# A change to a kernel

A Trainium2 kernel in Tile. Each change is traced through the code before it is run; then its result is given, and at the end why.

## The inputs

From the reference program:

~~~python
D_MODEL = 1024
BATCH = 1
SEQ = 512
DEPTH = 1
CTX_LEN = 256
GRID_W = 64
N_MOD = 6
EPS = 1e-6
LRU_WIDTH = 1024
LRU_BLOCKS = 8
LRU_BLOCK = LRU_WIDTH // LRU_BLOCKS
CONV_WIDTH = 4
CONV_LEFT = 2
LRU_C = 8.0
HG_HEADS = 8
HG_DK = 128
HG_DV = 128
HG_QK_WIDTH = HG_HEADS * HG_DK
HG_V_WIDTH = HG_HEADS * HG_DV
HG_CHUNK = 64
N_EXPERTS = 32
TOP_K = 4
D_FF = 1024
SWIGLU_LIMIT = 7.0
SWIGLU_ALPHA = 1.702
MOE_BLOCK = 128
IN_SIZES = (LRU_WIDTH, LRU_WIDTH, HG_QK_WIDTH, HG_QK_WIDTH, HG_QK_WIDTH, HG_V_WIDTH, HG_V_WIDTH, D_MODEL, D_MODEL)
IN_COLS = sum(IN_SIZES)
kernel_name = "hybrid_rglru_hgrn2_moe_dit_block"
_first_inputs = setup_inputs
_narrow_inputs = setup_inputs
~~~

The reference program's inputs, by name, type and shape:

~~~text
x: float32 [1, 512, 1024]
c: float32 [1, 1024]
ctx: float32 [1, 256, 1024]
c_ctx: float32 [1024]
ada_w: float32 [1, 1024, 6144]
ada_b: float32 [1, 6144]
norm1_g: float32 [1, 1024]
norm2_g: float32 [1, 1024]
w_in: float32 [1, 1024, 9216]
lru_conv_w: float32 [1, 4, 1024]
lru_conv_b: float32 [1, 1024]
lru_wa: float32 [1, 2, 8, 128, 128]
lru_ba: float32 [1, 2, 8, 128]
lru_wx: float32 [1, 2, 8, 128, 128]
lru_bx: float32 [1, 2, 8, 128]
lru_lam: float32 [1, 2, 1024]
hg_lb_logits: float32 [2, 1024]
hg_norm_g: float32 [1, 128]
w_branch_a: float32 [1, 1024, 1024]
w_branch_b: float32 [1, 1024, 1024]
w_out: float32 [1, 1024, 1024]
router_w: float32 [1, 1024, 32]
router_b: float32 [1, 32]
moe_w1: float32 [1, 32, 1024, 2048]
moe_b1: float32 [1, 32, 2048]
moe_w2: float32 [1, 32, 1024, 1024]
moe_b2: float32 [1, 32, 1024]
final_g: float32 [1024]
~~~

## The kernel

This version passes the check below. Parts that the changes do not touch are left out, as marked.

~~~python
from contextlib import ExitStack
import concourse.bass as bass
import concourse.tile as tile
from concourse import mybir
from concourse.masks import make_identity
F32 = mybir.dt.float32
F32R = mybir.dt.float32r
BF16 = mybir.dt.bfloat16
I32 = mybir.dt.int32
U8 = mybir.dt.uint8
AF = mybir.ActivationFunctionType
OP = mybir.AluOpType
AX = mybir.AxisListType
PSUM = bass.MemoryType.PSUM
P = 128
D = 1024
KT = D // P
T = 512
TT = T // P
C = 256
CT = C // P
H = 8
E = 32
EPS = 1e-6
GELU_C = 0.7978845608028654
TRASH = 4 * T
def body(ctx, tc, a, out, dbg):
    nc = tc.nc
    V, S, G, PE = nc.vector, nc.scalar, nc.gpsimd, nc.tensor
    def pool(stack, name, bufs=1, **kw):
        return stack.enter_context(tc.tile_pool(name=name, bufs=bufs, reuse_waits="tile", **kw))
    cst = pool(ctx, "cst")
    ident = cst.tile([P, P], F32, name="ident")
    make_identity(nc, ident)
    ones = cst.tile([P, P], F32, name="ones")
    V.memset(ones, 1.0)
    epsc = cst.tile([P, 1], F32, name="epsc")
    V.memset(epsc, EPS)
    vecT = cst.tile([P, P], F32, name="vecT")
    sT = cst.tile([P, KT, 2], F32, name="sT")
    mod01 = cst.tile([P, 2, KT, 2], F32, name="mod01")
    scA = cst.tile([P, KT, 2], F32, name="scA")
    ngh = cst.tile([P, 1], F32, name="ngh")
    lbT = cst.tile([P, H], F32, name="lbT")
    omT = cst.tile([P, H], F32, name="omT")
    c2T = cst.tile([P, H], F32, name="c2T")
    lp = cst.tile([P, 16], F32, name="lp")
    ln = cst.tile([P, 16], F32, name="ln")
    bah = cst.tile([P, 32], F32, name="bah")
    def newton_rstd(st, r, var, n):
        q = st.tile([P, n], F32, name="nr_q", bufs=2)
        S.activation(q, var, AF.Sqrt)
        V.reciprocal(r, q)
        V.tensor_mul(q, r, r)
        V.tensor_mul(q, q, var)
        V.tensor_scalar(q, q, -0.5, 1.5, op0=OP.mult, op1=OP.add)
        V.tensor_mul(r, r, q)
# ... lines 58 to 62 left out
    def bank(p=None, name="aux"):
        return (p or psB).tile([P, 512], F32, name=name)
    ybp = pool(yst, "ybp")
    yb = ybp.tile([P, KT, T], F32, name="yb")
    hst = ExitStack()
    hp = pool(hst, "hp", side="right")
    hT = [hp.tile([P, KT, T], F32R, name=f"hT{i}") for i in range(2)]
    hcT = [hp.tile([P, KT, C], F32R, name=f"hcT{i}") for i in range(2)]
    mrow = {}
    with ExitStack() as st:
        s1 = pool(st, "s1")
        vec = s1.tile([P, P], F32, name="vec")
# ... lines 75 to 86 left out
        abias = s1.tile([1, 2 * D], F32, name="abias")
        S.dma_start(abias, a["ada_b"][:, 0:2 * D])
        xt = [s1.tile([P, D], F32, name=f"xt{t}") for t in range(TT + CT)]
# ... lines 90 to 93 left out
        for half in range(2):
            for k in range(KT):
                aw[half, k] = s1.tile([P, 2, 512], F32, name="aw", bufs=8)
# ... lines 97 to 103 left out
        th = s1.tile([P, 16], F32, name="th16")
# ... lines 105 to 109 left out
        e2 = s1.tile([P, 2, H], F32, name="e2")
        lg = vecT[:, 112:128].rearrange("p (l g) -> p l g", l=2)
        mx = s1.tile([P, H], F32, name="mx")
# ... lines 113 to 120 left out
        z = s1.tile([P, 16], F32, name="z16")
        ss = s1.tile([P, 16], F32, name="ss16")
        lam = vecT[:, 64:80]
        S.activation(z, lam, AF.Abs)
        S.activation(z, z, AF.Exp, scale=-1.0 / 64)
        for _ in range(6):
# ... lines 127 to 137 left out
        V.scalar_tensor_tensor(lp, lp, 2.0, z, op0=OP.mult, op1=OP.add)
        V.tensor_scalar_mul(lp, lp, 4.0)
        V.tensor_scalar_mul(ln, lp, -1.0)
        ssq = s1.tile([P, TT + CT], F32, name="ssq")
        rst = s1.tile([P, TT + CT], F32, name="rst")
        junk = s1.tile([P, D], F32, name="junk")
        xT = s1.tile([P, KT, T], F32, name="xT")
        cT = s1.tile([P, KT, C], F32, name="cT")
# ... lines 146 to 160 left out
        for half in range(2):
# ... lines 162 to 171 left out
            mr = s1.tile([P, 256], F32, name="mr", bufs=2)
# ... lines 173 to 185 left out
            for s, (src, dst, n) in enumerate(((xT, hT, T), (cT, hcT, C))):
                for k in range(half * 4, half * 4 + 4):
                    A_, B_ = scA[:, k, s:s + 1], mod01[:, 0, k, s:s + 1]
# ... lines 189 to 197 left out
    def wpiece(src, shape=None, dst=None, bufs=4):
        raw = wp.tile([P, 512], F32, name="w_raw", bufs=4)
        nc.sync.dma_start(raw if shape is None else raw.rearrange("p (s c) -> p s c", s=shape), src)
        hi = (dst or wp).tile([P, 512], F32R, name="w_hi", bufs=bufs)
        lo = (dst or wp).tile([P, 512], F32R, name="w_lo", bufs=bufs)
        S.copy(hi, raw)
        V.tensor_sub(lo, raw, hi.bitcast(F32))
        return hi, lo
    def mm3(acc, l, r, first, last):
        for i, (x, y) in enumerate(((l[0], r[0]), (l[0], r[1]), (l[1], r[0]))):
            PE.matmul(acc, x, y, start=first and i == 0, stop=last and i == 2)
    w_in = a["w_in"][0].rearrange("r (s c) -> r s c", c=D)
    def project(cols, act, n=4, ctx_cols=0, tform=False, shape=None):
        accs = [bank(psA, "acc") for _ in range(n)]
        caccs = [bank() for _ in range(CT)] if ctx_cols else []
        for k in range(KT):
            w = wpiece(cols(k), shape)
            f, l = k == 0, k == KT - 1
            for c in range(n):
                cs = slice(c * P, (c + 1) * P)
                if tform:
                    mm3(accs[c], [h[:, k, cs] for h in act], w, f, l)
                else:
                    mm3(accs[c], [x[:, cs] for x in w], [h[:, k, :] for h in act], f, l)
            for c in range(len(caccs)):
                mm3(caccs[c], [h[:, k, c * P:(c + 1) * P] for h in hcT], w, f, l)
        return accs, caccs
    def win(s, c0):
        return lambda k: w_in[k * P:(k + 1) * P, s, c0:c0 + 512]
    with ExitStack() as st:
        hg = pool(st, "hg")
        v = hg.tile([P, TT, D], F32, name="v")
        vc = hg.tile([P, CT, D], F32, name="vc")
        bm = [hg.tile([P, T], F32, name=f"bm{d}") for d in range(2)]
        tri = [hg.tile([P, P], U8, name=f"tri{d}") for d in range(2)]
        trn = [hg.tile([P, P], F32, name=f"trn{d}") for d in range(2)]
        sb = [[hg.tile([P, T], F32, name=f"sb{d}{i}") for i in range(2)] for d in range(2)]
        lbb = hg.tile([P, D], F32, name="lbb")
        c2b = hg.tile([P, D], F32, name="c2b")
        with ExitStack() as s2:
            lt = pool(s2, "lt")
            for d in range(2):
                V.memset(bm[d], 1.0)
                V.memset(bm[d].rearrange("p (b c) -> p b c", c=P)[:, :, (0, P - 1)[d]:(0, P - 1)[d] + 1], 0.0)
                tf = lt.tile([P, P], F32, name="tf")
                G.affine_select(out=tf, in_=ones, pattern=[[(1, -1)[d], P]], base=0,
                                channel_multiplier=(-1, 1)[d], compare_op=OP.is_ge, fill=0.0)
                V.tensor_copy(tri[d], tf)
                G.affine_select(out=trn[d], in_=ones, pattern=[[(-1, 1)[d], P]], base=0,
                                channel_multiplier=(1, -1)[d], compare_op=OP.is_gt, fill=0.0)
                for i in range(2):
                    V.memset(sb[d][i], 0.0)
            l2 = lt.tile([P, 2, D], F32, name="l2")
            nc.gpsimd.dma_start(l2, a["hg_lb_logits"][None, :, :].to_broadcast([P, 2, D]))
            mxb = lt.tile([P, D], F32, name="mxb")
            V.tensor_max(mxb, l2[:, 0], l2[:, 1])
            V.tensor_sub(l2, l2, mxb[:, None, :].to_broadcast([P, 2, D]))
            S.activation(l2, l2, AF.Exp)
            V.tensor_add(mxb, l2[:, 0], l2[:, 1])
# ... lines 257 to 259 left out
        with ExitStack() as s2:
            l3 = pool(s2, "l3")
            ab = l3.tile([1, 4 * D], F32, name="ab")
            S.dma_start(ab, a["ada_b"][:, 2 * D:])
            for i in range(2):
                pm = bank(psA, "acc")
                for k in range(KT):
                    w = l3.tile([P, 2 * D], F32, name="aw2", bufs=2)
                    S.dma_start(w, a["ada_w"][0, k * P:(k + 1) * P, (2 + 2 * i) * D:(4 + 2 * i) * D])
                    for j in range(4):
                        o_ = pm[32 * j:32 * j + 1, :]
                        if k == 0:
                            PE.matmul(o_, ones[0:1, 0:1], ab[:, i * 2 * D + j * 512:][:, :512], start=True, stop=False,
                                      tile_position=(0, 32 * j))
                        PE.matmul(o_, sT[:, k, 0:1], w[:, j * 512:(j + 1) * 512], start=False, stop=k == KT - 1,
                                  tile_position=(0, 32 * j))
                mrow[i] = cst.tile([P, 512], F32, name=f"mrow{i}")
                for j in range(4):
                    (S.copy if j % 2 else V.tensor_copy)(mrow[i][32 * j:32 * j + 1, :], pm[32 * j:32 * j + 1, :])
        hw = pool(st, "hw", 2)
        for half in range(2):
            cs = slice(half * 512, half * 512 + 512)
            accs, caccs = project(win(5, half * 512), hT, ctx_cols=512, tform=True)
            for t in range(TT):
                (S.copy if t % 2 else V.tensor_copy)(v[:, t, cs], accs[t])
            for t in range(CT):
                (S.copy if t % 2 else V.tensor_copy)(vc[:, t, cs], caccs[t])
        sbi = [0, 0]
        reach = (((0, 64), (32, 64), (64, 128), (96, 128)), ((0, 32), (0, 64), (64, 96), (64, 128)))
        def head(p, hh, u, k, q2, sg, S0):
            h = 2 * p + hh
            o = bank(name="aux")
            hcols = slice(h * P, (h + 1) * P)
            first = True
            for d in range(2):
                c = 2 * d + hh
                rv = slice(None, None, -1) if d else slice(None)
                lf, kh, qh = u[:, c, :], k[:, c, :], q2[:, hh, :]
                gb = hw.tile([P, T], F32, name="gb")
                V.tensor_tensor_scan(gb[:, rv], bm[d][:, rv], lf[:, rv], 0.0, op0=OP.mult, op1=OP.add)
                g8 = gb.rearrange("p (c t) -> p c t", t=64)
                g4 = gb.rearrange("p (b t) -> p b t", t=P)
                mid, bnd, end = (31, 63, 127) if d == 0 else (32, 64, 0)
                f0, f1 = (0, 1) if d == 0 else (1, 0)
                Bt = hw.tile([P, T], F32, name="Bt")
                At = hw.tile([P, T], F32, name="At")
                Ot = hw.tile([P, TT, 2, 64], F32, name="Ot")
                Kt = hw.tile([P, T], F32, name="Kt")
                Gt = hw.tile([P, T], F32, name="Gt")
                eg = hw.tile([P, TT], F32, name="eg")
                b8 = lambda t: t.rearrange("p (c t) -> p c t", t=64)
                b4 = lambda t: t.rearrange("p (b t) -> p b t", t=P)
                V.tensor_sub(b8(Bt), g8, g8[:, :, mid:mid + 1].to_broadcast([P, 8, 64]))
                S.activation(At, Bt, AF.Exp)
                S.activation(Bt, Bt, AF.Exp, scale=-1.0)
                V.scalar_tensor_tensor(At, At, 0.5, qh, op0=OP.mult, op1=OP.mult)
                V.tensor_mul(Bt, Bt, kh)
                o4 = Ot.rearrange("p b c t -> p b (c t)")
                V.tensor_sub(o4, g4, g4[:, :, bnd:bnd + 1].to_broadcast([P, TT, P]))
                S.activation(Ot[:, :, f0, :], Ot[:, :, f0, :], AF.Exp, scale=-1.0)
                S.activation(Ot[:, :, f1, :], Ot[:, :, f1, :], AF.Exp)
                q4, k4 = (x.rearrange("p (b c t) -> p b c t", c=2, t=64) for x in (qh, kh))
                V.tensor_mul(Ot[:, :, f0, :], Ot[:, :, f0, :], k4[:, :, f0, :])
                V.scalar_tensor_tensor(Ot[:, :, f1, :], Ot[:, :, f1, :], 0.5, q4[:, :, f1, :], op0=OP.mult, op1=OP.mult)
                V.tensor_sub(b4(Kt), g4[:, :, end:end + 1].to_broadcast([P, TT, P]), g4)
                S.activation(Kt, Kt, AF.Exp)
                V.tensor_mul(Kt, Kt, kh)
# ... lines 327 to 330 left out
                for b in range(TT):
                    c0 = b * P
                    for j in range(4):
                        s0 = slice(c0 + 32 * j, c0 + 32 * j + 32)
                        t0, t1 = reach[d][j]
                        PE.matmul(sc[32 * j:32 * j + 32, c0 + t0:c0 + t1], Bt[:, s0], At[:, c0 + t0:c0 + t1],
                                  start=True, stop=True, tile_position=(0, 32 * j))
                    PE.matmul(sc[64 * f0:64 * f0 + 64, c0 + 64 * f1:c0 + 64 * f1 + 64], Ot[:, b, f0, :], Ot[:, b, f1, :],
# ... lines 339 to 353 left out
                kt = hw.tile([P, 3 * P], F32, name="kt")
# ... lines 355 to 359 left out
                for i, b in enumerate(order):
# ... lines 361 to 364 left out
                    if i < 3:
                        sn = hw.tile([P, P], F32, name="sn", bufs=4)
                        V.scalar_tensor_tensor(sn, st_, eg[:, b:b + 1], up[:, i * P:(i + 1) * P], op0=OP.mult, op1=OP.add)
                        st_ = sn
            sq = hw.tile([P, T], F32, name="sq")
# ... lines 370 to 376 left out
            if "o" in dbg:
                od = hw.tile([P, T], F32, name="od")
                V.tensor_copy(od, o)
                nc.sync.dma_start(dbg["o"][:, h, :], od)
        for p in range(H // 2):
            accs, caccs = project(lambda k: w_in[k * P:(k + 1) * P, 3:5, p * 256:p * 256 + 256], hT, ctx_cols=512, shape=2)
            u = hg.tile([P, 4, T], F32, name="u")
            kk = hg.tile([P, 4, T], F32, name="kk")
# ... lines 385 to 392 left out
            uc = hg.tile([P, CT, 512], F32, name="uc")
            kc = hg.tile([P, CT, 512], F32, name="kc")
# ... lines 395 to 420 left out
            S0 = hg.tile([P, 4, P], F32, name="S0")
# ... lines 422 to 425 left out
            q2 = hg.tile([P, 2, T], F32, name="q2")
            sg = hg.tile([P, 2, T], F32, name="sg")
# ... lines 428 to 436 left out
    ya = yap.tile([P, KT, T], F32, name="ya")
    mp = pool(yst, "mp")
    thm = [mp.tile([P, KT, T], F32, name=f"thm{i}") for i in range(2)]
    with ExitStack() as st:
        rg = pool(st, "rg")
        W = C + T
        us = []
        for half in range(2):
            accs, caccs = project(win(0, half * 512), hT, ctx_cols=512)
            axc = rg.tile([P, CT, 512], F32, name="axc")
            for t in range(CT):
                (S.copy if t % 2 else V.tensor_copy)(axc[:, t, :], caccs[t])
            for c in range(4):
# ... lines 450 to 453 left out
                u = rg.tile([P, W], F32, name="ru", bufs=8)
# ... lines 455 to 463 left out
        def lru(g):
            u = us[g]
            wg = rg.tile([P, 2, 2, P], F32, name="wg", bufs=2)
            for i, n in enumerate(("lru_wa", "lru_wx")):
                nc.sync.dma_start(wg[:, i], a[n][0, :, g].rearrange("d i j -> i d j"))
            rt = rg.tile([P, 2, W], F32, name="rt")
            it = rg.tile([P, 2, W], F32, name="it")
            mt = rg.tile([P, 2, W], F32, name="mt")
            for d in range(2):
# ... lines 473 to 485 left out
                a2 = rg.tile([P, W], F32, name="a2")
# ... lines 487 to 489 left out
            hs = rg.tile([P, 2, W], F32, name="hs")
# ... lines 491 to 499 left out
            V.tensor_add(ya[:, g, :], hs[:, 0, C:], hs[:, 1, C:])
        def merge_gate(i, half):
            accs, _ = project(win(7 + i, half * 512), hT)
            for c in range(4):
                S.activation(thm[i][:, half * 4 + c, :], accs[c], AF.Tanh, scale=0.5)
        def branch_gate(half):
            accs, _ = project(win(1, half * 512), hT)
            for c in range(4):
                g = half * 4 + c
                x = accs[c]
                t1 = rg.tile([P, T], F32, name="ge1", bufs=2)
                S.activation(t1, x, AF.Square)
                V.tensor_scalar(t1, t1, GELU_C * 0.044715, GELU_C, op0=OP.mult, op1=OP.add)
                V.tensor_mul(t1, t1, x)
                S.activation(t1, t1, AF.Tanh)
                V.scalar_tensor_tensor(t1, t1, 1.0, x, op0=OP.add, op1=OP.mult)
                V.scalar_tensor_tensor(ya[:, g, :], t1, 0.5, ya[:, g, :], op0=OP.mult, op1=OP.mult)
# ... lines 517 to 526 left out
    mg = [op_.tile([P, KT, T], F32R, name=f"mg{i}") for i in range(2)]
    with ExitStack() as st:
        bp = pool(st, "bp")
        yz = []
        for i, y in enumerate((yb, ya)):
            hi = bp.tile([P, KT, T], F32R, name=f"yh{i}")
            lo = bp.tile([P, KT, T], F32R, name=f"yl{i}")
            for k in range(KT):
                S.copy(hi[:, k, :], y[:, k, :])
                V.tensor_sub(lo[:, k, :], y[:, k, :], hi[:, k, :].bitcast(F32))
            yz.append((hi, lo))
        for half in range(2):
            for i, (w, th) in enumerate((("w_branch_b", thm[1]), ("w_branch_a", thm[0]))):
                accs, _ = project(lambda k: a[w][0, k * P:(k + 1) * P, half * 512:half * 512 + 512], yz[i])
                for c in range(4):
                    j = half * 4 + c
                    V.scalar_tensor_tensor(th[:, j, :], th[:, j, :], 1.0, accs[c], op0=OP.add, op1=OP.mult)
                    if i:
                        V.tensor_add(th[:, j, :], th[:, j, :], thm[1][:, j, :])
                        S.copy(mg[0][:, j, :], th[:, j, :])
                        V.tensor_sub(mg[1][:, j, :], th[:, j, :], mg[0][:, j, :].bitcast(F32))
    if "mg" in dbg:
        nc.sync.dma_start(dbg["mg"], thm[0])
    yst.close()
    mo = pool(ctx, "mo")
    base = mo.tile([P, TT, D], F32, name="base")
    hp3 = [mo.tile([P, TT, D], BF16, name=f"hp{i}") for i in range(3)]
    m5b = mo.tile([P, D], F32, name="m5b")
    L = mo.tile([P, TT, E], F32, name="L")
    Gd = mo.tile([P, TT, E], F32, name="Gd")
    info = mo.tile([P, TT, E, 6], BF16, name="info")
    pos = mo.tile([P, TT, E], F32, name="pos")
    cnt = mo.tile([1, E], I32, name="cnt")
    b1p = mo.tile([96, 2 * D], BF16, name="b1p")
    sel = mo.tile([96, E], BF16, name="sel")
    acc = tc.dram_tile([TRASH + P, 256], F32, name="acc")
    def split3(dst, src, tmp):
        for i in range(3):
            S.copy(dst[i], src)
            if i < 2:
                V.tensor_sub(tmp, src, dst[i])
                src = tmp
    V.memset(sel, 0.0)
    for i in range(3):
        G.affine_select(out=sel[32 * i:32 * i + 32, :], in_=ones[32 * i:32 * i + 32, :E], pattern=[[-1, E]], base=0,
                        channel_multiplier=1, compare_op=OP.is_equal, fill=0.0)
    with ExitStack() as st:
        wk = pool(st, "b1")
        b1t = wk.tile([E, 2 * D], F32, name="b1t", bufs=1)
        b1u = wk.tile([E, 2 * D], F32, name="b1u", bufs=1)
        S.dma_start(b1t, a["moe_b1"][0])
        split3([b1p[32 * i:32 * i + 32, :] for i in range(3)], b1t, b1u)
    with ExitStack() as st:
        wo = pool(st, "wo")
        wk = pool(st, "wk", 2)
        zt = wk.tile([P, 256], F32, name="zt", bufs=1)
        V.memset(zt, 0.0)
        G.dma_start(acc.rearrange("(p a) c -> p a c", p=P), zt[:, None, :].to_broadcast([P, (TRASH + P) // P, 256]))
        for t in range(TT):
            nc.sync.dma_start(base[:, t, :], a["x"][0, t * P:(t + 1) * P, :])
        m2b = wk.tile([P, D], F32, name="m2b", bufs=1)
        m3b = wk.tile([P, D], F32, name="m3b", bufs=1)
        m4b = wk.tile([P, D], F32, name="m4b", bufs=1)
        n2b = wk.tile([P, D], F32, name="hr", bufs=1)
        S.dma_start(n2b, a["norm2_g"].to_broadcast([P, D]))
        for i, dst in enumerate((m2b, m3b, m4b, m5b)):
            for hf in range(2):
                j = 2 * (i % 2) + hf
                G.partition_broadcast(dst[:, hf * 512:(hf + 1) * 512], mrow[i // 2][32 * j:32 * j + 1, :], channels=P)
        V.tensor_scalar_mul(m2b, m2b, 0.5)
        V.scalar_tensor_tensor(m4b, m4b, 1.0, n2b, op0=OP.add, op1=OP.mult)
        rw = wk.tile([P, KT, E], F32, name="rw", bufs=1)
        S.dma_start(rw, a["router_w"][0].rearrange("(k p) e -> p k e", p=P))
        rb = wk.tile([P, E], F32, name="rb", bufs=1)
        S.dma_start(rb, a["router_b"].to_broadcast([P, E]))
        io32 = wk.tile([P, E], F32, name="io32", bufs=1)
        G.iota(io32, [[1, E]], base=0, channel_multiplier=0, allow_small_or_imprecise_dtypes=True)
        pid4 = wk.tile([P, 1], F32, name="pid4", bufs=1)
        G.iota(pid4, [[0, 1]], base=0, channel_multiplier=4, allow_small_or_imprecise_dtypes=True)
        onesb = wk.tile([P, P], BF16, name="onesb", bufs=1)
        V.memset(onesb, 1.0)
        before = wk.tile([P, P], BF16, name="before", bufs=1)
        G.affine_select(out=before, in_=onesb, pattern=[[1, P]], base=0, channel_multiplier=-1,
                        compare_op=OP.is_gt, fill=0.0)
        wos = [[wpiece(a["w_out"][0, k * P:(k + 1) * P, hf * 512:(hf + 1) * 512],
                       **({} if k < 2 else {"dst": wo, "bufs": 2 * KT - 4})) for hf in range(2)] for k in range(KT)]
        v8 = wk.tile([P, TT, 8], F32, name="v8", bufs=1)
        i8 = wk.tile([P, TT, 8], mybir.dt.uint32, name="i8", bufs=1)
        for t in range(TT):
            ts_ = slice(t * P, (t + 1) * P)
            for hf in range(2):
# ... lines 618 to 621 left out
                tmp = wk.tile([P, 512], F32, name="otmp")
                V.tensor_mul(tmp, po, m2b[:, hs_])
                V.tensor_add(base[:, t, hs_], base[:, t, hs_], tmp)
            sq = wk.tile([P, D], F32, name="hn")
            var = wk.tile([P, 1], F32, name="var")
            r = wk.tile([P, 1], F32, name="rs")
# ... lines 628 to 632 left out
            if "h2" in dbg:
                nc.sync.dma_start(dbg["h2"][ts_, :], sq)
                nc.sync.dma_start(dbg["x1"][ts_, :], base[:, t, :])
            h2T = wk.tile([P, KT, P], F32, name="h2T", bufs=1)
            for hf in range(2):
                pt = bank()
                for k in range(4):
                    PE.transpose(pt[:, k * P:(k + 1) * P], sq[:, hf * 512 + k * P:hf * 512 + (k + 1) * P], ident)
                (S.copy if hf else V.tensor_copy)(h2T[:, hf * 4:hf * 4 + 4, :].rearrange("p k t -> p (k t)"), pt)
            pl = bank()
            for k in range(KT):
                PE.matmul(pl[:, :E], h2T[:, k, :], rw[:, k, :], start=k == 0, stop=k == KT - 1)
            V.tensor_add(L[:, t, :], pl[:, :E], rb)
            V.max(v8[:, t, :], L[:, t, :])
            V.max_index(i8[:, t, :], v8[:, t, :], L[:, t, :])
            split3([h[:, t, :] for h in hp3], sq, wk.tile([P, D], F32, name="hr", bufs=1))
        if "logits" in dbg:
            nc.sync.dma_start(dbg["logits"].rearrange("(a p) e -> p a e", p=P), L)
        ex = wk.tile([P, TT, 4], F32, name="ex", bufs=1)
        V.tensor_sub(ex, v8[:, :, 0:4], v8[:, :, 0:1].to_broadcast([P, TT, 4]))
        S.activation(ex, ex, AF.Exp)
        den = wk.tile([P, TT, 1], F32, name="den", bufs=1)
        V.tensor_reduce(den, ex, axis=AX.X, op=OP.add)
        V.reciprocal(den, den)
        V.tensor_mul(ex, ex, den.to_broadcast([P, TT, 4]))
        fi = wk.tile([P, TT, 4], F32, name="fi", bufs=1)
        V.tensor_copy(fi, i8[:, :, 0:4])
        oh = wk.tile([P, TT, 4, E], F32, name="oh", bufs=1)
        og = wk.tile([P, TT, 4, E], F32, name="og", bufs=1)
        mk = wk.tile([P, TT, E], F32, name="mk", bufs=1)
        mkb = wk.tile([P, TT, E], BF16, name="mkb", bufs=1)
        for t in range(TT):
            V.tensor_tensor(oh[:, t], io32[:, None, :].to_broadcast([P, 4, E]), fi[:, t, :, None].to_broadcast([P, 4, E]),
                            op=OP.is_equal)
            V.tensor_mul(og[:, t], oh[:, t], ex[:, t, :, None].to_broadcast([P, 4, E]))
        V.tensor_reduce(mk, oh.rearrange("p t k e -> p t e k"), axis=AX.X, op=OP.add)
        V.tensor_reduce(Gd, og.rearrange("p t k e -> p t e k"), axis=AX.X, op=OP.add)
        V.tensor_copy(mkb, mk)
        pp = bank()
        fl = lambda t: t.rearrange("p t e -> p (t e)")
        PE.matmul(pp[:, :P], before, fl(mkb), start=True, stop=False)
        for t in range(TT):
            for t2 in range(t):
                PE.matmul(pp[:, t * E:(t + 1) * E], onesb, mkb[:, t2, :], start=False, stop=t == TT - 1 and t2 == t - 1)
        V.scalar_tensor_tensor(fl(pos), pp[:, :P], 1.0, fl(mk), op0=OP.add, op1=OP.mult)
        V.tensor_scalar_add(fl(pos), fl(pos), -1.0)
        pn = bank()
        for t in range(TT):
            PE.matmul(pn[:, :E], onesb, mkb[:, t, :], start=t == 0, stop=t == TT - 1)
        V.tensor_copy(cnt, pn[0:1, :E])
        for t in range(TT):
            V.memset(info[:, t, :, 0:1], 4.0 * P * t)
        V.tensor_copy(info[:, :, :, 1:2].rearrange("p t e o -> p (t e o)"), pid4.to_broadcast([P, TT * E]))
        V.memset(info[:, :, :, 2:3], 1.0)
        gr = wk.tile([P, TT, E], F32, name="gr", bufs=1)
        split3([info[:, :, :, 3 + i] for i in range(3)], Gd, gr)
    pre.close()
    with ExitStack() as st:
        ew = pool(st, "ew")
        ek = pool(st, "ek", 2)
        ps = pool(st, "ps", 1, space=PSUM)
        iota = ek.tile([P, P], F32, name="iota", bufs=1)
        G.iota(iota, [[1, P]], base=0, channel_multiplier=0, allow_small_or_imprecise_dtypes=True)
        tr0 = ek.tile([P, 1], F32, name="tr0", bufs=1)
        gp = ek.tile([P, 1], F32, name="gp", bufs=1)
        G.iota(tr0, [[0, 1]], base=TRASH, channel_multiplier=1, allow_small_or_imprecise_dtypes=True)
        for g in range(4):
            V.memset(gp[32 * g:32 * g + 32, :], float(g))
        V.tensor_sub(gp, gp, tr0)
        def gather(sel_pos, s0, n):
            oh = ek.tile([P, TT, 64], BF16, name="oh")
            for t in range(TT):
                V.tensor_scalar(oh[:, t, :n], iota[:, s0:s0 + n], sel_pos(t), None, op0=OP.is_equal)
            ht = ek.tile([P, KT, 64], F32, name="ht")
            for hf in range(2):
                pg = ps.tile([P, 4, P], F32, name="pg", bufs=2)
                for k in range(4):
                    ks = slice((hf * 4 + k) * P, (hf * 4 + k + 1) * P)
                    for t in range(TT):
                        for i in range(3):
                            PE.matmul(pg[:, k, :n], hp3[i][:, t, ks], oh[:, t, :n],
                                      start=t == 0 and i == 0, stop=t == TT - 1 and i == 2)
                S.copy(ht[:, hf * 4:hf * 4 + 4, :n], pg[:, :, :n])
            return oh, ht
        def slots(e, oh, b):
            pi = ps.tile([P, 6], F32, name="pi")
            for t in range(TT):
                for g in range(4):
                    PE.matmul(pi[32 * g:32 * g + 32, :], oh[:, t, b:b + 32], info[:, t, e, :],
                              start=t == 0, stop=t == TT - 1, tile_position=(0, 32 * g))
            tt = ek.tile([P, 2], F32, name="tt", bufs=4)
            idx = ek.tile([P, 1], I32, name="idx", bufs=4)
            gv = ek.tile([P, 1], F32, name="gv", bufs=4)
            V.tensor_scalar(tt[:, 0:1], pi[:, 2:3], gp, tr0, op0=OP.mult, op1=OP.add)
            V.tensor_reduce(tt[:, 1:2], pi[:, 0:2], axis=AX.X, op=OP.add)
            V.tensor_add(idx, tt[:, 0:1], tt[:, 1:2])
            V.tensor_reduce(gv, pi[:, 3:6], axis=AX.X, op=OP.add)
            return idx, gv
        def up(e, ht, b, w1):
            q = ps.tile([P, 512], F32, name="q", bufs=2)
            gs = [slice(32 * g, 32 * g + 32) for g in range(4)]
            for g in range(4):
                PE.matmul(q[gs[g], :], sel[:, e:e + 1].to_broadcast([96, 32]), b1p[:, g * 512:(g + 1) * 512],
                          start=True, stop=False, tile_position=(0, 32 * g))
            for k in range(KT):
                for g in range(4):
                    PE.matmul(q[gs[g], :], ht[:, k, b:b + 32], w1[k][:, g * 512:(g + 1) * 512],
                              start=False, stop=k == KT - 1, tile_position=(0, 32 * g))
            qv = q.rearrange("p (j two) -> p j two", two=2)
            hg, sg, hu, at = (ek.tile([P, 256], F32, name=n) for n in ("hg", "sg", "hu", "at"))
            V.tensor_scalar_min(hg, qv[:, :, 0], 7.0)
            S.activation(sg, hg, AF.Sigmoid, scale=1.702)
            V.tensor_scalar(hu, qv[:, :, 1], 7.0, -7.0, op0=OP.min, op1=OP.max)
            V.scalar_tensor_tensor(hu, hu, 1.0, hg, op0=OP.add, op1=OP.mult)
            V.tensor_mul(hu, hu, sg)
            V.transpose(at, hu)
            return at
        def down(at, w2, idx, gv):
            y = ps.tile([P, 256], F32, name="y", bufs=2)
            for k in range(KT):
                for g in range(4):
                    PE.matmul(y[32 * g:32 * g + 32, :], at[:, k * 32:(k + 1) * 32], w2[k][:, g * 256:(g + 1) * 256],
                              start=k == 0, stop=k == KT - 1, tile_position=(0, 32 * g))
            ys = ek.tile([P, 256], F32, name="ys")
            S.mul(ys, y, gv)
            G.indirect_dma_start(out=acc, out_offset=bass.IndirectOffsetOnAxis(ap=idx, axis=0),
                                 in_=ys, in_offset=None, compute_op=OP.add)
        def blocks(e, oh, ht, bs, w1, w2):
            s_ = [slots(e, oh, b) for b in bs]
            ats = [up(e, ht, b, w1) for b in bs]
            for (idx, gv), at in zip(s_, ats):
                down(at, w2, idx, gv)
        cv = [nc.values_load(cnt[0:1, e:e + 1], min_val=0, max_val=T) for e in range(E)]
        for e in range(E):
            w1, w2 = [], []
            for k in range(KT):
                w = ew.tile([P, 2 * D], F32, name="w1", bufs=9)
                nc.sync.dma_start(w, a["moe_w1"][0, e, k * P:(k + 1) * P, :])
                w1.append(w)
            w2v = a["moe_w2"][0, e].rearrange("(g j r) d -> j g r d", g=4, r=32)
            for k in range(KT):
                w = ew.tile([P, D], F32, name="w2", bufs=9)
                nc.sync.dma_start(w, w2v[k])
                w2.append(w)
            here = lambda t: pos[:, t, e:e + 1]
            oh, ht = gather(here, 0, 64)
            blocks(e, oh, ht, (0, 32), w1, w2)
            def more(s0):
                with tc.If(cv[e] > s0):
                    if s0 < 128:
                        oh, ht = gather(here, s0, 32)
                        blocks(e, oh, ht, (0,), w1, w2)
                        more(s0 + 32)
                    else:
                        left = ek.tile([P, TT], F32, name="left")
                        V.tensor_scalar_add(left, pos[:, :, e], -float(s0))
                        with tc.For_i(0, (cv[e] - (s0 - 31)) // 32, 1):
                            oh, ht = gather(lambda t: left[:, t:t + 1], 0, 32)
                            V.tensor_scalar_add(left, left, -32.0)
                            blocks(e, oh, ht, (0,), w1, w2)
            more(64)
            if e == 0:
                b2 = ek.tile([E, D], F32, name="b2", bufs=1)
                S.dma_start(b2, a["moe_b2"][0])
                gT = ek.tile([E, T], F32, name="gT", bufs=1)
                pt = ps.tile([P, 512], F32, name="q", bufs=2)
                for t in range(TT):
                    PE.transpose(pt[:E, t * P:(t + 1) * P], Gd[:, t, :], ident)
                V.tensor_copy(gT, pt[:E, :])
                for t in range(TT):
                    for hf in range(2):
                        hs_ = slice(hf * 512, (hf + 1) * 512)
                        pb_ = ps.tile([P, 512], F32, name="q", bufs=2)
                        PE.matmul(pb_, gT[:, t * P:(t + 1) * P], b2[:, hs_], start=True, stop=True)
                        tmp = ek.tile([P, 512], F32, name="btmp")
                        V.tensor_mul(tmp, pb_, m5b[:, hs_])
                        V.tensor_add(base[:, t, hs_], base[:, t, hs_], tmp)
    with ExitStack() as st:
        fp = pool(st, "fp", 2)
        fg = fp.tile([P, D], F32, name="fg", bufs=1)
        S.dma_start(fg, a["final_g"][None, :].to_broadcast([P, D]))
        av = acc[0:TRASH, :].rearrange("(t p g) c -> t p (g c)", p=P, g=4)
        for t in range(TT):
            y = fp.tile([P, D], F32, name="fy")
            nc.sync.dma_start(y, av[t])
            V.tensor_mul(y, y, m5b)
            V.tensor_add(y, y, base[:, t, :])
            sq = fp.tile([P, D], F32, name="fsq")
            var = fp.tile([P, 1], F32, name="fvar")
            r = fp.tile([P, 1], F32, name="fr")
# ... lines 823 to 827 left out
INS = ["x", "c", "ctx", "c_ctx", "ada_w", "ada_b", "norm1_g", "norm2_g", "w_in", "lru_conv_w", "lru_conv_b",
       "lru_wa", "lru_ba", "lru_wx", "lru_bx", "lru_lam", "hg_lb_logits", "hg_norm_g", "w_branch_a", "w_branch_b",
       "w_out", "router_w", "router_b", "moe_w1", "moe_b1", "moe_w2", "moe_b2", "final_g"]
def kernel(**inputs):
    import numpy as np
    import concourse.bacc as bacc
    from concourse.bass_utils import run_bass_kernel_spmd
    nc = bacc.Bacc("TRN2", target_bir_lowering=False, num_devices=1)
    arrays, args = {}, {}
    for name in INS:
        x = np.ascontiguousarray(inputs[name])
        arrays[f"in_{name}_dram"] = x
        args[name] = nc.dram_tensor(f"in_{name}_dram", x.shape, mybir.dt.from_np(x.dtype), kind="ExternalInput").ap()
    out = nc.dram_tensor("out_0_dram", (1, T, D), F32, kind="ExternalOutput").ap()
    with tile.TileContext(nc) as tc, ExitStack() as ctx:
        body(ctx, tc, args, out, {})
    r = run_bass_kernel_spmd(nc, [arrays], core_ids=[0])
    return r.results[0]["out_0_dram"]
~~~

## The check

Each version is built for the chip and then run in the instruction-level simulator with its race detector on. The run must end, and the outputs must be finite and agree with the reference within bounds. A version can fail by a data race, a semaphore race, a deadlock, NaN or inf, wrong values, a read of memory that it has not written, or a refusal by the build. The simulator fills memory that was never written with NaN and refuses most reads of bytes that still belong to an earlier tile. Tile gives a tile its slot at its first write; tiles of one tag take their slots in the order in which the code first writes them, while other ready work may be reordered; a deadlock over slots is found when the kernel is built.

## Change 1, to the kernel above

~~~diff
--- before.py
+++ after.py
@@ -257,6 +257,13 @@
             V.reciprocal(mxb, mxb)
             V.tensor_mul(lbb, l2[:, 0], mxb)
             V.scalar_tensor_tensor(c2b, l2[:, 1], 0.5, mxb, op0=OP.mult, op1=OP.mult)
+        for half in range(2):
+            cs = slice(half * 512, half * 512 + 512)
+            accs, caccs = project(win(5, half * 512), hT, ctx_cols=512, tform=True)
+            for t in range(TT):
+                (S.copy if t % 2 else V.tensor_copy)(v[:, t, cs], accs[t])
+            for t in range(CT):
+                (S.copy if t % 2 else V.tensor_copy)(vc[:, t, cs], caccs[t])
         with ExitStack() as s2:
             l3 = pool(s2, "l3")
             ab = l3.tile([1, 4 * D], F32, name="ab")
@@ -277,13 +284,6 @@
                 for j in range(4):
                     (S.copy if j % 2 else V.tensor_copy)(mrow[i][32 * j:32 * j + 1, :], pm[32 * j:32 * j + 1, :])
         hw = pool(st, "hw", 2)
-        for half in range(2):
-            cs = slice(half * 512, half * 512 + 512)
-            accs, caccs = project(win(5, half * 512), hT, ctx_cols=512, tform=True)
-            for t in range(TT):
-                (S.copy if t % 2 else V.tensor_copy)(v[:, t, cs], accs[t])
-            for t in range(CT):
-                (S.copy if t % 2 else V.tensor_copy)(vc[:, t, cs], caccs[t])
         sbi = [0, 0]
         reach = (((0, 64), (32, 64), (64, 128), (96, 128)), ((0, 32), (0, 64), (64, 96), (64, 128)))
         def head(p, hh, u, k, q2, sg, S0):
@@ -556,7 +556,7 @@
     Gd = mo.tile([P, TT, E], F32, name="Gd")
     info = mo.tile([P, TT, E, 6], BF16, name="info")
     pos = mo.tile([P, TT, E], F32, name="pos")
-    cnt = mo.tile([1, E], I32, name="cnt")
+    cnt = mo.tile([1, E + 1], I32, name="cnt")
     b1p = mo.tile([96, 2 * D], BF16, name="b1p")
     sel = mo.tile([96, E], BF16, name="sel")
     acc = tc.dram_tile([TRASH + P, 256], F32, name="acc")
@@ -679,7 +679,8 @@
         pn = bank()
         for t in range(TT):
             PE.matmul(pn[:, :E], onesb, mkb[:, t, :], start=t == 0, stop=t == TT - 1)
-        V.tensor_copy(cnt, pn[0:1, :E])
+        V.tensor_copy(cnt[:, :E], pn[0:1, :E])
+        V.tensor_reduce(cnt[:, E:E + 1], pn[0:1, :E], axis=AX.X, op=OP.max)
         for t in range(TT):
             V.memset(info[:, t, :, 0:1], 4.0 * P * t)
         V.tensor_copy(info[:, :, :, 1:2].rearrange("p t e o -> p (t e o)"), pid4.to_broadcast([P, TT * E]))
@@ -691,8 +692,8 @@
         ew = pool(st, "ew")
         ek = pool(st, "ek", 2)
         ps = pool(st, "ps", 1, space=PSUM)
-        iota = ek.tile([P, P], F32, name="iota", bufs=1)
-        G.iota(iota, [[1, P]], base=0, channel_multiplier=0, allow_small_or_imprecise_dtypes=True)
+        iota = ek.tile([P, 160], F32, name="iota", bufs=1)
+        G.iota(iota, [[1, 160]], base=0, channel_multiplier=0, allow_small_or_imprecise_dtypes=True)
         tr0 = ek.tile([P, 1], F32, name="tr0", bufs=1)
         gp = ek.tile([P, 1], F32, name="gp", bufs=1)
         G.iota(tr0, [[0, 1]], base=TRASH, channel_multiplier=1, allow_small_or_imprecise_dtypes=True)
@@ -700,10 +701,10 @@
             V.memset(gp[32 * g:32 * g + 32, :], float(g))
         V.tensor_sub(gp, gp, tr0)
         def gather(sel_pos, s0, n):
-            oh = ek.tile([P, TT, 64], BF16, name="oh")
+            oh = ek.tile([P, TT, 96], BF16, name="oh")
             for t in range(TT):
                 V.tensor_scalar(oh[:, t, :n], iota[:, s0:s0 + n], sel_pos(t), None, op0=OP.is_equal)
-            ht = ek.tile([P, KT, 64], F32, name="ht")
+            ht = ek.tile([P, KT, 96], F32, name="ht")
             for hf in range(2):
                 pg = ps.tile([P, 4, P], F32, name="pg", bufs=2)
                 for k in range(4):
@@ -714,59 +715,58 @@
                                       start=t == 0 and i == 0, stop=t == TT - 1 and i == 2)
                 S.copy(ht[:, hf * 4:hf * 4 + 4, :n], pg[:, :, :n])
             return oh, ht
-        def slots(e, oh, b):
+        def keep():
+            return (ek.tile([P, 256], F32, name="at", bufs=6), ek.tile([P, 1], I32, name="idx", bufs=8),
+                    ek.tile([P, 1], F32, name="gv", bufs=8))
+        def slots(e, oh, b, kp):
             pi = ps.tile([P, 6], F32, name="pi")
             for t in range(TT):
                 for g in range(4):
                     PE.matmul(pi[32 * g:32 * g + 32, :], oh[:, t, b:b + 32], info[:, t, e, :],
                               start=t == 0, stop=t == TT - 1, tile_position=(0, 32 * g))
             tt = ek.tile([P, 2], F32, name="tt", bufs=4)
-            idx = ek.tile([P, 1], I32, name="idx", bufs=4)
-            gv = ek.tile([P, 1], F32, name="gv", bufs=4)
+            _, idx, gv = kp
             V.tensor_scalar(tt[:, 0:1], pi[:, 2:3], gp, tr0, op0=OP.mult, op1=OP.add)
             V.tensor_reduce(tt[:, 1:2], pi[:, 0:2], axis=AX.X, op=OP.add)
             V.tensor_add(idx, tt[:, 0:1], tt[:, 1:2])
             V.tensor_reduce(gv, pi[:, 3:6], axis=AX.X, op=OP.add)
-            return idx, gv
-        def up(e, ht, b, w1):
-            q = ps.tile([P, 512], F32, name="q", bufs=2)
-            gs = [slice(32 * g, 32 * g + 32) for g in range(4)]
-            for g in range(4):
-                PE.matmul(q[gs[g], :], sel[:, e:e + 1].to_broadcast([96, 32]), b1p[:, g * 512:(g + 1) * 512],
-                          start=True, stop=False, tile_position=(0, 32 * g))
+        GS = [slice(32 * g, 32 * g + 32) for g in range(4)]
+        def up(e, ht, bs, w1, kps):
+            qs = [ps.tile([P, 512], F32, name="q", bufs=3) for _ in bs]
+            for q in qs:
+                for g in range(4):
+                    PE.matmul(q[GS[g], :], sel[:, e:e + 1].to_broadcast([96, 32]), b1p[:, g * 512:(g + 1) * 512],
+                              start=True, stop=False, tile_position=(0, 32 * g))
             for k in range(KT):
-                for g in range(4):
-                    PE.matmul(q[gs[g], :], ht[:, k, b:b + 32], w1[k][:, g * 512:(g + 1) * 512],
-                              start=False, stop=k == KT - 1, tile_position=(0, 32 * g))
-            qv = q.rearrange("p (j two) -> p j two", two=2)
-            hg, sg, hu, at = (ek.tile([P, 256], F32, name=n) for n in ("hg", "sg", "hu", "at"))
-            V.tensor_scalar_min(hg, qv[:, :, 0], 7.0)
-            S.activation(sg, hg, AF.Sigmoid, scale=1.702)
-            V.tensor_scalar(hu, qv[:, :, 1], 7.0, -7.0, op0=OP.min, op1=OP.max)
-            V.scalar_tensor_tensor(hu, hu, 1.0, hg, op0=OP.add, op1=OP.mult)
-            V.tensor_mul(hu, hu, sg)
-            V.transpose(at, hu)
-            return at
-        def down(at, w2, idx, gv):
-            y = ps.tile([P, 256], F32, name="y", bufs=2)
+                for q, b in zip(qs, bs):
+                    for g in range(4):
+                        PE.matmul(q[GS[g], :], ht[:, k, b:b + 32], w1[k][:, g * 512:(g + 1) * 512],
+                                  start=False, stop=k == KT - 1, tile_position=(0, 32 * g))
+            for q, (at, _, _) in zip(qs, kps):
+                qv = q.rearrange("p (j two) -> p j two", two=2)
+                hg, sg, hu = (ek.tile([P, 256], F32, name=n) for n in ("hg", "sg", "hu"))
+                V.tensor_scalar_min(hg, qv[:, :, 0], 7.0)
+                S.activation(sg, hg, AF.Sigmoid, scale=1.702)
+                V.tensor_scalar(hu, qv[:, :, 1], 7.0, -7.0, op0=OP.min, op1=OP.max)
+                V.scalar_tensor_tensor(hu, hu, 1.0, hg, op0=OP.add, op1=OP.mult)
+                V.tensor_mul(hu, hu, sg)
+                V.transpose(at, hu)
+        def down(w2, kps):
+            ys = [ps.tile([P, 256], F32, name="y", bufs=2) for _ in kps]
             for k in range(KT):
-                for g in range(4):
-                    PE.matmul(y[32 * g:32 * g + 32, :], at[:, k * 32:(k + 1) * 32], w2[k][:, g * 256:(g + 1) * 256],
-                              start=k == 0, stop=k == KT - 1, tile_position=(0, 32 * g))
-            ys = ek.tile([P, 256], F32, name="ys")
-            S.mul(ys, y, gv)
-            G.indirect_dma_start(out=acc, out_offset=bass.IndirectOffsetOnAxis(ap=idx, axis=0),
-                                 in_=ys, in_offset=None, compute_op=OP.add)
-        def blocks(e, oh, ht, bs, w1, w2):
-            s_ = [slots(e, oh, b) for b in bs]
-            ats = [up(e, ht, b, w1) for b in bs]
-            for (idx, gv), at in zip(s_, ats):
-                down(at, w2, idx, gv)
-        cv = [nc.values_load(cnt[0:1, e:e + 1], min_val=0, max_val=T) for e in range(E)]
-        for e in range(E):
+                for y, (at, _, _) in zip(ys, kps):
+                    for g in range(4):
+                        PE.matmul(y[GS[g], :], at[:, k * 32:(k + 1) * 32], w2[k][:, g * 256:(g + 1) * 256],
+                                  start=k == 0, stop=k == KT - 1, tile_position=(0, 32 * g))
+            for y, (_, idx, gv) in zip(ys, kps):
+                yo = ek.tile([P, 256], F32, name="yo")
+                S.mul(yo, y, gv)
+                G.indirect_dma_start(out=acc, out_offset=bass.IndirectOffsetOnAxis(ap=idx, axis=0),
+                                     in_=yo, in_offset=None, compute_op=OP.add)
+        def load(e):
             w1, w2 = [], []
             for k in range(KT):
-                w = ew.tile([P, 2 * D], F32, name="w1", bufs=9)
+                w = ew.tile([P, 2 * D], F32, name="w1", bufs=10)
                 nc.sync.dma_start(w, a["moe_w1"][0, e, k * P:(k + 1) * P, :])
                 w1.append(w)
             w2v = a["moe_w2"][0, e].rearrange("(g j r) d -> j g r d", g=4, r=32)
@@ -774,39 +774,61 @@
                 w = ew.tile([P, D], F32, name="w2", bufs=9)
                 nc.sync.dma_start(w, w2v[k])
                 w2.append(w)
+            return w1, w2
+        cv = [nc.values_load(cnt[0:1, e:e + 1], min_val=0, max_val=T) for e in range(E)]
+        LAST = 160
+        for e in range(E):
+            w1, w2 = load(e)
             here = lambda t: pos[:, t, e:e + 1]
-            oh, ht = gather(here, 0, 64)
-            blocks(e, oh, ht, (0, 32), w1, w2)
-            def more(s0):
-                with tc.If(cv[e] > s0):
-                    if s0 < 128:
-                        oh, ht = gather(here, s0, 32)
-                        blocks(e, oh, ht, (0,), w1, w2)
-                        more(s0 + 32)
-                    else:
-                        left = ek.tile([P, TT], F32, name="left")
-                        V.tensor_scalar_add(left, pos[:, :, e], -float(s0))
-                        with tc.For_i(0, (cv[e] - (s0 - 31)) // 32, 1):
-                            oh, ht = gather(lambda t: left[:, t:t + 1], 0, 32)
-                            V.tensor_scalar_add(left, left, -32.0)
-                            blocks(e, oh, ht, (0,), w1, w2)
-            more(64)
+            oh, ht = gather(here, 0, 96)
+            kps = [keep() for _ in range(5)]
+            for b in range(2):
+                slots(e, oh, 32 * b, kps[b])
+            up(e, ht, (0, 32), w1, kps[:2])
+            def more_up(b):
+                with tc.If(cv[e] > 32 * b):
+                    o, h, b0 = (oh, ht, 64) if b == 2 else (*gather(here, 32 * b, 32), 0)
+                    slots(e, o, b0, kps[b])
+                    up(e, h, (b0,), w1, kps[b:b + 1])
+                    if b < 4:
+                        more_up(b + 1)
+            def more_down(b):
+                with tc.If(cv[e] > 32 * b):
+                    down(w2, kps[b:b + 1])
+                    if b < 4:
+                        more_down(b + 1)
+            more_up(2)
+            down(w2, kps[:2])
+            more_down(2)
             if e == 0:
                 b2 = ek.tile([E, D], F32, name="b2", bufs=1)
                 S.dma_start(b2, a["moe_b2"][0])
                 gT = ek.tile([E, T], F32, name="gT", bufs=1)
-                pt = ps.tile([P, 512], F32, name="q", bufs=2)
+                pt = ps.tile([P, 512], F32, name="q", bufs=3)
                 for t in range(TT):
                     PE.transpose(pt[:E, t * P:(t + 1) * P], Gd[:, t, :], ident)
                 V.tensor_copy(gT, pt[:E, :])
                 for t in range(TT):
                     for hf in range(2):
                         hs_ = slice(hf * 512, (hf + 1) * 512)
-                        pb_ = ps.tile([P, 512], F32, name="q", bufs=2)
+                        pb_ = ps.tile([P, 512], F32, name="q", bufs=3)
                         PE.matmul(pb_, gT[:, t * P:(t + 1) * P], b2[:, hs_], start=True, stop=True)
                         tmp = ek.tile([P, 512], F32, name="btmp")
                         V.tensor_mul(tmp, pb_, m5b[:, hs_])
                         V.tensor_add(base[:, t, hs_], base[:, t, hs_], tmp)
+        with tc.If(nc.values_load(cnt[0:1, E:E + 1], min_val=0, max_val=T) > LAST):
+            for e in range(E):
+                with tc.If(cv[e] > LAST):
+                    left = ek.tile([P, TT], F32, name="left")
+                    V.tensor_scalar_add(left, pos[:, :, e], -float(LAST))
+                    with tc.For_i(0, (cv[e] - (LAST - 31)) // 32, 1):
+                        w1, w2 = load(e)
+                        oh, ht = gather(lambda t: left[:, t:t + 1], 0, 32)
+                        V.tensor_scalar_add(left, left, -32.0)
+                        kp = keep()
+                        slots(e, oh, 0, kp)
+                        up(e, ht, (0,), w1, [kp])
+                        down(w2, [kp])
     with ExitStack() as st:
         fp = pool(st, "fp", 2)
         fg = fp.tile([P, D], F32, name="fg", bufs=1)
~~~

### Trace

1. The diff, in order.
   - The value projection (`win(5, ...)`) moves from after the `l3` block to before it. It touches PSUM tags `acc` and `aux`, the `w_*` tags, `v` and `vc`.
   - `cnt` grows to `[1, E + 1]`, and a `V.tensor_reduce(..., op=OP.max)` fills column 32.
   - `iota` grows to 160 columns; `oh` and `ht` grow to 96 columns.
   - `keep()` makes `at` (6 slots), `idx` (8) and `gv` (8). `slots` and `up` now fill tiles passed to them.
   - `up` and `down` interleave several blocks by `k`. Tag `q` goes to 3 banks, and `ys` becomes `yo`.
   - `w1` goes from 9 to 10 slots, with loading in `load(e)`.
   - `more` splits into `more_up` and `more_down`. Counts above 160 go to a tail after all experts, where weights are reloaded.

2. Moved projection. It reads `hT`, `hcT` and `w_in`, all ready before both positions. It writes `v` and `vc`, which nothing in the `l3` block touches. The `l3` block reads `ab`, `sT`, `ones` and `w`, and writes `mrow`. `acc` tiles are first written in the new code order and copied out at once. `hw` is still opened straight after `l3` closes, and Tile waits on reused bytes. This closes.

3. `cnt`. `pn[0:1, :E]` holds counts identical on all partitions. The max reads one PSUM operand on VectorE and writes SBUF. Its values are integers at most 512, exact in fp32 and in I32. Could a precision check refuse an I32 output? A max accumulates nothing, so no rounding arises. The Trainium skill does not say how the builder treats this output dtype, so a small doubt stays. Column 32 is written before its `values_load` in the tail.

4. PSUM. `pg` 2, `pi` 1, `q` 3, `y` 2 give 8 banks of 8, with `pre.close()` ahead. `pre`'s pools are opened in omitted lines. Each `pg` is 4*128*4 = 2048 bytes, one bank, and 96 columns stay inside each 128 stride.

5. SBUF in bytes per partition for the expert phase.
   - `ew`: 10*8192 + 9*4096 = 118784.
   - `ek`: iota 640, tr0 and gp 64, oh 1536, ht 6144, tt 128, idx and gv 512, at 6144, hg/sg/hu 6144, yo 2048, left 64, b2 4096, gT 2048, btmp 4096; total 33664.
   - `mo`: 16384 + 24576 + 4096 + L/Gd/pos 1536 + info 1536 + cnt 160 + b1p 4096 + sel 64 = 52448.
   - `cst`: 2208 for the printed constants plus 4096 for two `mrow` tiles = 6304.
   
   The sum is 211200. The Trainium skill's page on SBUF gives about 208 KiB usable, about 212,800 bytes, so about 1,600 are spare. Omitted lines could hold another small constant; the printed lines fit.

6. Accumulation bits. Can interleaving two blocks let one `start` clear another's bits? The Trainium skill's PSUM page says a first matmul clears one bank over the quadrants it writes. In `up`, `qs[0]` and `qs[1]` are different banks, and the four `g` writes use four different quadrants. At k=0 both bias matmuls precede the weight ones, and k=7 stops each. `down` has the same shape with two `y` banks. In `gather`, groups k=0..3 share a bank but run one after another; a later `start` clears bits of finished sums, not data. In `slots`, the groups for g are in different quadrants. No fault.

7. Slots of `at`. Expert 0 first writes at0 and at1 (slots 0,1), then at2..at4 inside the conditionals (2,3,4). Expert 1's at0 takes slot 5. Its at1 needs expert 0's at0, last read by `down(w2, kps[:2])`, which is written earlier. at2 and at3 follow at1 and at2 of expert 0, whose readers also come earlier. `idx` and `gv`: 8 slots, 5 per expert. Expert 1's fourth needs expert 0's first, read by an earlier scatter. No cycle.

8. Slots of `oh` and `ht`, two each. The outer pair takes one slot, b=3 the other, and b=4 the outer's slot. The outer pair's last readers are `slots(e, o, 64, ...)` and `up(e, h, (64,), ...)` at b=2, before `more_up(3)` is traced. Thus the release precedes the need. The outer tile is last read at one conditional level and its slot rewritten two levels deeper, both on one path. No cycle shows.

9. `q` and `y`. `up` for two blocks takes 2 of 3 `q` banks, and a third block can use the last. `down` takes 2 of 2 `y`, with both needed together; earlier users release through `S.mul`. `hg`, `sg` and `hu` rotate over 2 and are consumed in order.

10. Are at2..at4 read unwritten? `more_up(b)` writes under nested tests `cv[e] > 32b` for b=2,3,4, and `more_down(b)` reads under the identical nest. Count 70: both run b=2 only. Count 130: both run 2, 3 and 4. Count 50: neither. Written exactly when read. The write in one `If` and read in another rests on Tile's semaphore handling across branches, which it generates itself.

11. Indices. Block 2 uses oh columns 64:96 for positions 64..95. b=3 uses `iota[:, 96:128]` and b=4 uses `iota[:, 128:160]`, the new width. Tail: `left = pos - 160`, trips (c-129)//32. c=161 gives 1, c=192 gives 1, c=193 gives 2, c=512 gives 11, covering 352 slots. `left` drops by 32 after each gather has read it. Tokens of other experts (-1) stay negative. `here` late binding is used within its own iteration.

12. Weights. `w1` of expert e is read until `more_up(4)`, `w2` until `more_down(4)`. The next loads have 2 and 1 free slots, the rest wait for readers written earlier. Inside the tail loop, 8 of 10 and 8 of 9 are used per trip.

13. Scatter. `yo` is a full 256-column row per partition and `idx` is unique within a DMA: spare rows go to `TRASH + p`, distinct per partition. Successive accumulates on `acc` are separate accesses of one tracked tile, so Tile waits between them. The final read of `acc` follows the tail.

14. Registers. All `cv` stay live into the tail. At expert 0 the passing code already held all 32 beside a loop's own values. In the tail the 33rd value is spent on its outer test. The peak grows by about one at most.

15. No certain fault was found. The riskiest new access is the read of at2..at4 in `more_down`; `with tc.If(cv[e] > 32 * b):`, identical in `more_up`, closes it. Remaining risks are the margin of about 1,600 bytes, the I32 output of the max, and the builder's handling of tiles shared across conditionals. The forecast is a pass.

Verdict before the run: it passes the check (chance of passing: 77 in 100).

### Result

The version deadlocked.

~~~text
DeadlockException: Deadlock detected!
Tile oh_7942 (needed by I-7941, BassTileConditionalBlock from kernel.py::789) is waiting for a slot of tag 'oh' (without tag= or offset=, a tile's tag is its name) of pool 'ek' (bufs=2); only 1 of that tag's slots is held (by oh_7615), but this control-flow block can't start until as many are free as its body uses.
If the tiles on a line above must be live at the same time, raise bufs= for their tag or give some of them another tag.
  line 864, in kernel: with tile.TileContext(nc) as tc, ExitStack() as ctx:
~~~

## Trying a fix

The message says that the conditional block I-7941, opened by the outermost `with tc.If(cv[e] > 32 * b):` of `more_up`, needs `oh_7942` while `oh_7615` holds one of the two slots of `oh`. `oh_7615` is the 96-column gather. Block 2 reads it inside that `If`, so it stays held until the block ends. The body also gathers for b=3 and b=4, two more tiles of the same tag, where one slot is free. Step 8 counted a release inside the body, but the slot stays held until the block ends. The line `o, h, b0 = (oh, ht, 64) if b == 2 else ...` set this off, and `ht` has the same shape. The inner gathers need slots that the outer pair does not hold. A third full slot of both tags costs 3840 bytes; separate 32-column tags with one slot cost 1280.

~~~diff
--- before.py
+++ after.py
@@ -702,8 +702,9 @@
         V.tensor_sub(gp, gp, tr0)
         def gather(sel_pos, s0, n):
-            oh = ek.tile([P, TT, 96], BF16, name="oh")
+            nb = 2 if n == 96 else 1
+            oh = ek.tile([P, TT, n], BF16, name=f"oh{n}", bufs=nb)
             for t in range(TT):
                 V.tensor_scalar(oh[:, t, :n], iota[:, s0:s0 + n], sel_pos(t), None, op0=OP.is_equal)
-            ht = ek.tile([P, KT, 96], F32, name="ht")
+            ht = ek.tile([P, KT, n], F32, name=f"ht{n}", bufs=nb)
             for hf in range(2):
                 pg = ps.tile([P, 4, P], F32, name="pg", bufs=2)
@@ -814,5 +815,5 @@
                         pb_ = ps.tile([P, 512], F32, name="q", bufs=3)
                         PE.matmul(pb_, gT[:, t * P:(t + 1) * P], b2[:, hs_], start=True, stop=True)
-                        tmp = ek.tile([P, 512], F32, name="btmp")
+                        tmp = ek.tile([P, 512], F32, name="btmp", bufs=1)
                         V.tensor_mul(tmp, pb_, m5b[:, hs_])
                         V.tensor_add(base[:, t, hs_], base[:, t, hs_], tmp)
~~~

The block enters with the outer pair in its own tags and the 32-column tags free. One slot serves b=3 and then b=4, as the single slot of `pi` already served nested blocks in the passing kernel. The new tags add 1280 bytes and one slot of `btmp` gives back 2048, so the total falls to 210432. What remains is that `at`, `idx` and `gv` tiles written in one conditional are read in another, which the deadlock may have hidden. Chance of passing: 72 in 100.

The patched version passed the check.

The pass confirms that separate tags for the 32-column gathers remove the wait, and that one slot carries b=3 and then b=4; it was not run on a chip. The patch cures the fault for the check. It gives up overlap between conditional gathers, since `oh32` and `ht32` have one slot each, and between successive `btmp` tiles. No run left the `btmp` hunk out, so its need is not proven.

One detail given before the run needs correcting. The message does not show that I-7941 is the outermost `If`. Its number comes directly before `oh_7942`, and in the code the first tile after an `If` of `more_up` is an `oh` only for b=3 and b=4. The body of the b=3 block makes the gathers for both b=3 and b=4. So I-7941 is most likely the nested `If` of b=3, which starts while the enclosing b=2 block still holds `oh_7615`. The count is the same: two slots wanted and one free.

## Why change 1 failed

Tile schedules a conditional as one unit, and the message adds the rule that decides the case: the block "can't start until as many are free as its body uses". A tile from outside that is read inside keeps its slot until the outermost such block ends, and so also through the start of a block nested in it.

In the passing kernel two slots sufficed, because `blocks(e, oh, ht, (0, 32), w1, w2)` finished with the outer pair before `more(64)`, so nothing inside the block read it.

On a chip. The build stops while the instructions are being ordered, so no program exists and nothing reaches a chip.

The trace in hindsight. Step 8 went wrong. It named the exact tiles, then said "Thus the release precedes the need" because the b=2 readers are traced before `more_up(3)`. It assumed that slots are claimed one write at a time inside an `If`, where demand had to be counted at block entry. The printed b=2 branch and the nested gathers show what to count.

Step 7 reasons write by write too. Its tag survives the entry count: `at` has 6 slots, 2 are held for the outer pair, and the body of `more_up` writes 3. Step 9 skipped that count for `q`; the body writes 3 tiles into 3 slots, which works because the outer two are consumed before it. Step 14's register peak was asserted, not derived. The byte sum in step 5 recounts to 211200. Step 15 mentioned tiles shared across conditionals only as a residual risk; the patched version keeps those accesses of `at`, `idx` and `gv`, and passed.

To carry over. For each Tile `If` and each tag that its body writes, add the slots still held at entry by tiles from outside that the block does not use itself to the number of tiles that the whole body uses, nested blocks included and at most `bufs`, and compare the sum with `bufs`. A tile from outside is still held if a reader of it stands in the block, or anywhere in an `If` that encloses the block and that the tile also comes from outside of; it may still be held if a reader stands later than the block. The body's share is the number of its tiles of the tag, but at most `bufs`: tiles used one after another can still share a slot, as the two `oh32` tiles do with `bufs=1`. Code order inside the body does not free such a slot for the start of the block or of one nested in it.
